# A change to a kernel

A Trainium2 kernel in raw Bass. Each change is traced through the code before it is run; then its result is given, and at the end why.

## The inputs

From the reference program:

~~~python
D_MODEL = 1024
BATCH = 1
SEQ = 256
DEPTH = 2
GRID_W = 64
CTX_LEN = 256
EPS = 1e-6
ROPE_BASE = 10000.0
QBLK = 128
HEAD_DIM = 64
SWA_HEADS = 4
SWA_KV_HEADS = 2
WINDOW = 128
DIFF_HEADS = 4
DIFF_QK_DIM = 32
DIFF_V_DIM = 64
MLA_HEADS = 4
MLA_Q_RANK = 192
MLA_KV_RANK = 128
MLA_NOPE = 64
MLA_ROPE = 32
MLA_V = 64
GDN_HEADS = 4
GDN_DK = 64
GDN_DV = 64
GDN_CONV = 5
GDN_CHUNK = 64
GDN_QKV = 2 * GDN_HEADS * GDN_DK + GDN_HEADS * GDN_DV
N_EXPERTS = 64
N_GROUPS = 8
TOPK_GROUPS = 4
TOP_K = 6
EXPERT_FF = 256
SHARED_FF = 256
ROUTED_SCALE = 2.5
MOE_BLOCK = 128
IN_SPLITS = (
    SWA_HEADS * HEAD_DIM,
    SWA_KV_HEADS * HEAD_DIM,
    SWA_KV_HEADS * HEAD_DIM,
    DIFF_HEADS * 2 * DIFF_QK_DIM,
    DIFF_HEADS * 2 * DIFF_QK_DIM,
    DIFF_HEADS * DIFF_V_DIM,
    MLA_Q_RANK,
    MLA_KV_RANK,
    MLA_ROPE,
    GDN_QKV,
    GDN_HEADS * GDN_DV,
    GDN_HEADS,
    GDN_HEADS,
    GDN_HEADS,
    GDN_HEADS,
)
IN_WIDTH = sum(IN_SPLITS)
~~~

The reference program's inputs, by name, type and shape:

~~~text
x: float32 [1, 256, 1024]
c: float32 [1, 1024]
ctx: float32 [1, 256, 1024]
c_ctx: float32 [1024]
w_ada: float32 [2, 1024, 6144]
b_ada: float32 [2, 6144]
norm1_g: float32 [2, 1024]
norm2_g: float32 [2, 1024]
w_in: float32 [2, 1024, 2672]
w_out: float32 [2, 1024, 1024]
swa_sinks: float32 [2, 4]
diff_lq1: float32 [2, 32]
diff_lk1: float32 [2, 32]
diff_lq2: float32 [2, 32]
diff_lk2: float32 [2, 32]
diff_norm_g: float32 [2, 64]
mla_q_norm_g: float32 [2, 192]
mla_kv_norm_g: float32 [2, 128]
mla_w_uq: float32 [2, 192, 384]
mla_w_ukv: float32 [2, 128, 512]
gdn_conv_w: float32 [2, 5, 768]
gdn_a_log_f: float32 [2, 4]
gdn_a_log_b: float32 [2, 4]
gdn_dt_bias_f: float32 [2, 4]
gdn_dt_bias_b: float32 [2, 4]
gdn_norm_g: float32 [2, 64]
moe_w_router: float32 [2, 1024, 64]
moe_bias: float32 [2, 64]
moe_w_gate: float32 [2, 64, 1024, 256]
moe_w_up: float32 [2, 64, 1024, 256]
moe_w_down: float32 [2, 64, 256, 1024]
shared_w_gate: float32 [2, 1024, 256]
shared_w_up: float32 [2, 1024, 256]
shared_w_down: float32 [2, 256, 1024]
final_norm_g: float32 [1024]
~~~

## The kernel

This version passes the check below. Parts that the changes do not touch are left out, as marked.

~~~python
from contextlib import ExitStack
import math
import numpy as np
import concourse.bass as bass
from concourse import mybir
from concourse.alu_op_type import AluOpType as ALU
ACT = mybir.ActivationFunctionType
AX = mybir.AxisListType
F32 = mybir.dt.float32
I32 = mybir.dt.int32
P = 128
D, KD = 1024, 1024 // P
SEQ = 256
T, NT, NLAT = 512, 4, 2
DEPTH = 2
IN_W = 2672
EPS = 1e-6
NE, TOPK, NG, TOPG = 64, 6, 8, 4
FF = 256
RING = 3
SLOT = KD * 768
# ... lines 22 to 41 left out
def loads_of(l):
    first, n = [], 0
# ... lines 44 to 102 left out
class Steps:
# ... lines 104 to 113 left out
    def done(self, engine, step, layer, *at, by=1):
        name = self.name(engine, step, layer)
        self.count[name] = self.count.get(name, 0) + by
        key = (engine, step, layer, *at)
        assert key not in self.seen, key
        self.seen[key] = self.count[name]
        return self.sem(name), by
    def after(self, engine, step, layer, *at):
        name = self.name(engine, step, layer)
        value = self.known[(engine, step, layer, *at)] if self.known else 1
        return self.sem(name), value
LATE = [(0, j, h) for j in range(3, 8) for h in range(2)] + [(1, j, h) for j in range(8) for h in range(2)]
def ring_chunks():
    late = [(l, 'half', 2 * j + h, 4 + k % 2) for k, (l, j, h) in enumerate(LATE)]
    first = ([(0, 'ada', j, j) for j in range(3)] + [(0, 'in', 3, 0), (0, 'in', 0, 1)] + late[:8] + [(0, 'in', 1, 0)]
# ... lines 129 to 133 left out
SLOT_OF, TURN_OF, BEFORE = {}, {}, {}
# ... lines 135 to 137 left out
        SLOT_OF[_l, _kind, _j] = _s
# ... lines 139 to 141 left out
def build(nc, io, out, known):
    with ExitStack() as ctx:
        st = Steps(nc, ctx, known)
        done, after = st.done, st.after
# ... lines 146 to 150 left out
        ring = sb('ring', RING * SLOT)
        x_t = sb('x_t', KD * T)
        h_t = sb('h_t', KD * T)
        rows = [sb(f'rows{l}', P) for l in range(DEPTH)]
# ... lines 155 to 167 left out
        def area(at, *dims, parts=P, dt=None):
            n = int(np.prod(dims))
            assert at + n <= ARENA, (at, n)
            v = arena[0:parts, at:at + n]
            if dt is not None:
                v = v.bitcast(dt)
            if len(dims) == 2:
                v = v.rearrange("p (a b) -> p a b", b=dims[1])
            if len(dims) == 3:
                v = v.rearrange("p (a b c) -> p a b c", b=dims[1], c=dims[2])
            return v, at + n
# ... lines 179 to 187 left out
        DZ, at = area(0, NT, 272)
        GP, at_gdn = area(at, 6, 520)
        x_rows, _ = area(at_gdn, NT, D)
        AV, at = area(at_gdn, NT, 128)
        BV, at = area(at, NT, 256)
# ... lines 193 to 202 left out
        QAT, at = area(at_qa, 2, T)
        KAT, at = area(at, T)
        RW, _ = area(at + T, 2, 768)
        RWH, _ = area(at + T, 4, 384)
        DQT, at = area(at, 2, T)
        tA, t_at = area(at_qa, 1024)
        tB, t_at = area(t_at, 1024)
        DSQ = ring[:, KD * 512:KD * 512 + NT * 4 * 64].rearrange("p (i n) -> p i n", n=64)
        DKT, at = area(at, 2, T)
        CV, _ = area(at, 6, T)
        PX = [PX3[:, q] for q in range(3)] + [area(at + 512, 512)[0]] + [ring[:, 2 * SLOT + 2048 + 512 * q:2 * SLOT + 2560 + 512 * q] for q in range(4)]
        CQT, at = area(at, 2, T, parts=96)
        CKT, at = area(at, T)
        KV, at = area(at, NT, 512)
        at_kf = at
        KF, at = area(at_kf, NT * 4, 96)
        PXT, _ = area(at_kf, 4, 512)
        SM, at = area(at, 512)
        NEGM, at = area(at, NT, 16)
        SUMS, at = area(at, NT, 16)
        RINV, at = area(at, NT, 16)
        ESINK, at = area(at, NT, 4)
        SST, at = area(at, NT, 4)
        GT, _ = area(NT * 272, NT, 768)
        at = at_gdn + 6 * T
        GQ, at = area(at, NT, 512, parts=64)
        GK, at = area(at, NT, 512, parts=64)
        at_w = at + 8 * NT * 8
        GA, at = area(ARENA - 256, NT, 8)
        GG, at = area(at, NT, 8)
        GB, at = area(at, NT, 8)
        GC, at = area(at, NT, 8)
        GN, at = area(at, NT, 8)
        GW, _ = area(at, NT * 8)
        GD, at = area(at, NT, 8)
        EG, at = area(at, NT, 8)
        EKD, at = area(at, NT, 8)
        BEG = GA
        QSQ = ring[:, 2 * SLOT:2 * SLOT + NT * 8 * 64].rearrange("p (i n) -> p i n", n=64)
        GSQ, _ = area(at_w, NT * 4, 64)
        blocks = [arena[:, q:q + 512] for q in list(range(at_gdn, at_gdn + 3072 - 511, 512)) + list(range(at_w, ARENA - 256 - 511, 512))]
        blocks += [ring[:, q:q + 512] for q in range(2 * SLOT, 3 * SLOT, 512)]
# ... lines 245 to 254 left out
        WK, at = area(0, NT, 6)
        WS, at = area(at, NT)
        VT, at = (arena[0:NE, at:at + T], at + T)
        LST, at = (arena[0:NE, at:at + T], at + T)
        LEFT, at = area(at, 1)
        COLS = NE * (T // CAP + 1)
        KEYS, at = area(at, NE, parts=NE)
        PERM, at = area(at, NE, parts=NE)
        RANKC, at = area(at, 8, parts=NE)
        MASK, at = area(at, NT, NE)
        EID, at = area(at, NE, parts=1, dt=I32)
        CODI, at = (arena[:, at:at + COLS].bitcast(I32), at + COLS)
        TOKI, at = (arena[:, at:at + COLS].bitcast(I32), at + COLS)
        cix, at = (arena[:, at:at + 3].bitcast(I32), at + 3)
        tix, at = (arena[:, at:at + 3].bitcast(I32), at + 3)
        at_sh = at
        HR, _ = area(at_sh, NT, D)
        xg, at = area(at, 3, D)
        SH1, _ = area(at + 2 * T, 2, T)
        SH2, _ = area(at + 4 * T, 2, T)
        xgT, at = area(at, 2, D)
        sg, at = area(at, 2, FF)
        hh, at = area(at, 2, FF)
        hhT, at = area(at, 2, FF)
        extra_at, fifth_at = ARENA - SLOT, ARENA - 2 * SLOT
        assert at <= fifth_at, (at, fifth_at)
        rstd2_s, at = area(fifth_at, T)
        rstd2_t, at = area(at, T)
        LG, at = area(at, NT, 64)
        CH, at = area(at, NT, 64)
        TOP8, at = area(at, NT * 8, 8)
        GSC, at = area(at, NT, 8)
        GT8, at = area(at, NT, 8)
        GIX, at = area(at, NT, 8, dt=I32)
        GIF, at = area(at, NT, 8)
        GMK, at = area(at, NT, 8)
        OHG, at = area(at, NT * 4, 8)
        E8, at = area(at, NT, 8)
        EIX, at = area(at, NT, 8, dt=I32)
        EIF, at = area(at, NT, 8)
        OH, at = area(at, NT * 6, 64)
        OH2, at = area(at, NT * 6, 64)
        VC, at = area(at, NT, 64)
# ... lines 298 to 304 stand in the diff
            if q >= 4:
                return ring[:, 2 * SLOT + (q - 4) * SLOT // 2:2 * SLOT + (q - 3) * SLOT // 2]
            return ring[:, q * SLOT:(q + 1) * SLOT]
        def chunk(l, kind, j=0):
            return slot(SLOT_OF[l, kind, j])
        def loaded(l, kind, j=0):
            return st.sem(f'slot{SLOT_OF[l, kind, j]}_loaded'), 48 * (TURN_OF[l, kind, j] + 1)
        def kview(v, n):
            return v.rearrange("p (k n) -> p k n", n=n)
        EXPERT_AFTER = {1: ('out', 1), 2: ('router', 0), 3: ('shared', 0)}
        def times_loaded(l, n):
            return l * len(range(n % SLOTS, NE, SLOTS)) + n // SLOTS + 1
        def expert_slot(l, n):
            if n % SLOTS == 4:
                return arena[:, fifth_at:fifth_at + SLOT]
            if n % SLOTS == 0:
                return arena[:, extra_at:extra_at + SLOT]
            return chunk(l, *EXPERT_AFTER[n % SLOTS])
        def expert_views(v):
            gu = v[:, 0:2 * KD * FF].rearrange("p (g k n) -> p g k n", g=2, n=FF)
            return gu, v[:, 2 * KD * FF:].rearrange("p (c n) -> p c n", n=D)
# ... lines 326 to 363 left out
        def unit_of(l, n):
            return max(u for u, first in enumerate(loads_of(l)) if first <= n)
# ... lines 366 to 370 left out
        def load_rows(queue, l):
            def row(dst, n, src):
                queue.dma_start(rows[l][dst:dst + n, :], src).then_inc(*done('DMA', 'rows.all', l, dst, by=16))
# ... lines 374 to 377 left out
            row(64, 8, r8(io['final_norm_g']))
            row(72, 8, r8(io['c'][0]))
            row(80, 8, r8(io['c_ctx']))
            row(88, 30, io['gdn_conv_w'][l].rearrange("a (k p) -> (a k) p", p=P))
        block = ctx.enter_context(nc.Block())
        @block.sync
        def _(sp):
            def load_chunk(l, kind, j):
                before = BEFORE[l, kind, j]
                if kind == 'router':
# ... lines 388 to 393 stand in the diff
                v, s = chunk(l, kind, j), st.sem(f'slot{SLOT_OF[l, kind, j]}_loaded')
                def put(dst, src):
                    sp.dma_start(dst, src).then_inc(s, 16)
                def by_rows(dst, src):
                    for k0, k1 in ((0, 3), (3, 6), (6, 8)):
                        put(dst[:, k0:k1], src[:, k0:k1])
                if kind == 'ada':
                    by_rows(kview(v, 768), io['w_ada'][l].rearrange("(k p) n -> p k n", p=P)[:, :, 768 * j:768 * j + 768])
                if kind == 'half':
                    by_rows(kview(v, 384), io['w_ada'][l].rearrange("(k p) n -> p k n", p=P)[:, :, 384 * j:384 * j + 384])
                if kind == 'in':
                    src = io['w_in'][l].rearrange("(k p) n -> p k n", p=P)
# ... lines 406 to 413 left out
                if kind == 'mla':
# ... lines 415 to 417 left out
                if kind == 'out':
                    by_rows(kview(v[:, 0:KD * 512], 512), io['w_out'][l].rearrange("(k p) n -> p k n", p=P)[:, :, 512 * j:512 * j + 512])
                if kind == 'router':
                    by_rows(kview(v[:, 0:KD * NE], NE), io['moe_w_router'][l].rearrange("(k p) n -> p k n", p=P))
                if kind == 'shared':
# ... lines 423 to 426 left out
            def freed(l, kind, j):
                return after('PE', *{'ada': ('mod.chunk', l, j), 'half': ('mod.half', l, j // 2, j % 2), 'in': ('proj.unit', l, (1, 3, 4)[j % 3], NT - 1) if j < 3 else ('proj.dqkv', l, 5),
                                     'mla': ('up.unit', l, 7), 'out': ('out.unit', l, 4 * j + 3),
                                     'router': ('rt.logits', l, tiles(l) - 1), 'shared': ('sh.down', l, KD - 1)}[kind])
            def load_expert(l, e, n, gu_sem, dn_sem):
# ... lines 432 to 434 left out
                sp.dma_start(gu[:, 0], w[0].rearrange("(p k) n -> p k n", k=KD)).then_inc(gu_sem, 16)
                sp.dma_start(gu[:, 1], w[1].rearrange("(p k) n -> p k n", k=KD)).then_inc(gu_sem, 16)
                sp.dma_start(dn, w[2].rearrange("(p k) n -> p k n", k=2)).then_inc(dn_sem, 16)
            def load_unit(l, u):
                unit, n0 = moe_units(l)[u], loads_of(l)[u]
                rows = [io[k][l] for k in ('moe_w_gate', 'moe_w_up', 'moe_w_down')]
                at_e = []
                for m, r in enumerate(unit):
                    n = n0 + m
                    if r < FIXED:
                        at_e.append([w[r] for w in rows])
                    else:
                        e = sp.value_load(EID[0:1, r:r + 1], min_val=0, max_val=NE - 1)
                        at_e.append([w[bass.ds(e, 1)].rearrange("o a b -> (o a) b") for w in rows])
                    gu, _ = expert_views(expert_slot(l, n))
                    if n >= SLOTS:
                        sp.wait_ge(m_sem(l, 'up_done'), unit_of(l, n - SLOTS) + 1)
                    elif n == 4:
                        sp.wait_ge(*after('DVE', 'rt.wts', l))
                    elif n > 0:
                        sp.wait_ge(*freed(l, *EXPERT_AFTER[n]))
                    else:
                        sp.wait_ge(*after('DVE', 'gdn.end', l))
                    for g in range(2):
                        sp.dma_start(gu[:, g], at_e[m][g].rearrange("(p k) n -> p k n", k=KD)).then_inc(st.sem(f'gu{n % SLOTS}_loaded'), 16)
                for m, r in enumerate(unit):
                    n = n0 + m
                    _, dn = expert_views(expert_slot(l, n))
                    if n >= SLOTS:
                        sp.wait_ge(m_sem(l, 'down_done'), unit_of(l, n - SLOTS) + 1)
                    sp.dma_start(dn, at_e[m][2].rearrange("(p k) n -> p k n", k=2)).then_inc(st.sem(f'dn{n % SLOTS}_loaded'), 16)
            sp.dma_start(cst[:], io['cst']).then_inc(*done('DMA', 'cst.all', 0, by=16))
            for s, name in enumerate(('x', 'ctx')):
                sp.dma_start(x_rows[:, 2 * s:2 * s + 2, :], io[name][0].rearrange("(i p) n -> p i n", p=P)
                             ).then_inc(*done('DMA', 'x.rows', 0, s, by=16))
            load_rows(sp, 0)
            for j in range(3):
                load_chunk(0, 'ada', j)
            for l in range(DEPTH):
                for lw, kind, j, _ in ring_chunks()[l][3 if l == 0 else 0:]:
                    load_chunk(lw, kind, j)
                sp.wait_ge(*after('DVE', 'rt.ids', l))
# ... lines 477 to 479 left out
                sp.wait_ge(*after('DVE', 'rt.flag', l))
                with sp.If(sp.value_load(flags[0:1, l:l + 1], min_val=0, max_val=NE * CODES) > 0):
                    with sp.Fori(0, NE) as e:
                        sp.wait_ge(m_sem(l, 'down_done'), rounds * e + n_units)
                        load_expert(l, e, 0, m_sem(l, 'more_loaded'), m_sem(l, 'more_loaded'))
                    sp.wait_ge(m_sem(l, 'down_done'), NE * rounds + n_units)
# ... lines 486 to 610 left out
        def _(pe):
            def mm(o, a, b, first=True, last=True):
                return pe.matmul(o, a, b, start=first, stop=last)
            def tr(o, a):
                return pe.transpose(o, a, ident[0:a.shape[0], 0:a.shape[0]])
            def wait(*step):
                pe.wait_ge(*after(*step))
            def squares_sum(l, norm, n):
# ... lines 619 to 621 left out
                last.then_inc(*done('PE', norm + '.sum', l))
# ... lines 623 to 630 left out
            def turn_modulation(j):
                wait('DVE', 'mod.rows', 0, j)
# ... lines 633 to 635 left out
                last.then_inc(*done('PE', 'mod.turn', 0, j))
            def modulate_half(k):
                lw, j, h = LATE[k]
                pe.wait_ge(*loaded(lw, 'half', 2 * j + h))
                if k >= 1:
                    wait('ACT', 'mod.rows', *LATE[k - 1])
# ... lines 642 to 646 left out
            def turn_half(k):
                lw, j, h = LATE[k]
                wait('ACT', 'mod.rows', lw, j, h)
# ... lines 650 to 652 left out
                last.then_inc(*done('PE', 'mod.turn', lw, j, h))
            wait('DMA', 'cst.all', 0)
            wait('DMA', 'rows.all', 0, 88)
            tr(bank[0][:, 0:118], rows[0][0:118, :]).then_inc(*done('PE', 'start.cols', 0))
            wait('DMA', 'x.rows', 0, 1)
# ... lines 658 to 663 left out
            for l in range(DEPTH):
# ... lines 665 to 669 left out
                if l == 0:
                    for j in range(3):
                        if j >= 2:
                            wait('DVE', 'mod.rows', 0, j - 2)
# ... lines 674 to 718 left out
                if l == 0:
                    turn_half(len(LATE) - 1)
                    wait('DMA', 'rows.all', 1, 88)
                    tr(bank[6][:, 384:502], rows[1][0:118, :]).then_inc(*done('PE', 'start.cols', 1))
                for k, (src, _, r, _) in enumerate(TR):
                    if k == 0:
                        wait('DVE', 'rope.a.sum', l)
# ... lines 726 to 729 left out
                    if k == 3:
                        wait('DVE', 'rope.b.sum', l)
# ... lines 732 to 760 left out
                for k, (src, _, r, _) in enumerate(TM):
                    if k == 0:
                        wait('DVE', 'rope.q.sum', l)
# ... lines 764 to 805 left out
                wait('DVE', 'att.y', l, tiles(l) - 1, 1)
# ... lines 807 to 901 left out
                last.then_inc(*done('PE', 'rt.logits', l, tiles(l) - 1))
                for i in range(tiles(l)):
                    for half in range(2):
                        if i >= 1:
                            wait('DVE' if half == 0 else 'ACT', 'rt.rows', l, i - 1, half)
                        for c in range(4):
                            last = tr(bank[2 + half][:, P * c:P * c + P], hT[:, 4 * half + c, P * i:P * i + P])
                        last.then_inc(*done('PE', 'rt.rows', l, i, half))
# ... lines 910 to 939 left out
                wait('ACT', 'rt.rows', l, tiles(l) - 1, 1)
                wait('DVE', 'rt.rows', l, tiles(l) - 1, 0)
# ... lines 942 to 1038 left out
                def tile_squares_sum(i):
                    name, to = ('fin', 0) if latent(l) else ('norm1', l + 1)
                    wait('ACT', name + '.sq', to, i)
                    for c in range(KD):
                        last = mm(bank[2][:, P * i:P * i + P], ones, SQ[:, i, P * c:P * c + P], c == 0, c == KD - 1)
                    last.then_inc(*done('PE', name + '.sum', to, i))
                wait('Pool', 'xg.diag', l)
                for i in range(tiles(l)):
                    wait('DVE', 'comb.sum', l, i, 3)
                    if i >= 2:
                        wait('DVE', 'comb.x', l, i - 2, KD - 1)
                    for c in range(KD):
# ... lines 1051 to 1057 stand in the diff
                for i in range(tiles(l) - 2, tiles(l)):
                    tile_squares_sum(i)
                wait('DVE', 'comb.x', l, tiles(l) - 1, KD - 1)
            wait('DVE', 'fin.scale', 0, KD - 1)
            for i in range(NLAT):
                for half in range(2):
                    for c in range(4):
                        last = tr(bank[2 * i + half][:, P * c:P * c + P], hT[:, 4 * half + c, P * i:P * i + P])
                    last.then_inc(*done('PE', 'fin.turn', 0, i, half))
        @block.vector
        def _(dve):
            def wait(*step):
                dve.wait_ge(*after(*step))
            def copy_out(k, dst, src, factor=1.0):
                if factor == 1.0:
                    return dve.tensor_copy(dst, src)
                return dve.tensor_scalar(dst, src, factor, None, ALU.mult)
            def tt(o, a, b, op=ALU.mult):
                return dve.tensor_tensor(o, a, b, op)
            def stt(o, a, s, b, op0=ALU.mult, op1=ALU.mult):
                return dve.scalar_tensor_tensor(out=o, in0=a, scalar=s, in1=b, op0=op0, op1=op1)
            def bcast(v, *shape):
                return v.unsqueeze(len(v.shape)).broadcast_to(tuple(shape))
            def rope(l, name, v, heads, dim, cos, sin, a, b):
# ... lines 1082 to 1091 left out
                tt(v, a, b, ALU.add).then_inc(*done('DVE', name + '.sum', l))
# ... lines 1093 to 1096 left out
            def add_bias(lw, part, m0, m1):
                md = mod_views(lw)[0]
                tt(md[:, m0:m1], bank[7 if part == 0 else 6][:, 112 * lw + 2 * m0:112 * lw + 2 * m1].rearrange("p (m g) -> p m g", g=2),
                   bcast(cols[lw][:, m0:m1], P, m1 - m0, 2), ALU.add).then_inc(*done('DVE', 'mod.bias', lw, part))
                wait('DVE', 'mod.bias', lw, part)
            def gain(lw, n):
                md, am = mod_views(lw)
                stt(am[:, n], md[:, 8 + 24 * n:16 + 24 * n], 1.0, bcast(cols[lw][:, 48 + 8 * n:56 + 8 * n], P, KD, 2), ALU.add, ALU.mult
                    ).then_inc(*done('DVE', 'mod.gain', lw, n))
            wait('PE', 'start.cols', 0)
            dve.tensor_copy(cols[0][:], bank[0][:, 0:118]).then_inc(*done('DVE', 'start.cols', 0, 0))
            for c in range(1, KD, 2):
                wait('PE', 'start.x', 0, c)
                dve.tensor_copy(xT[:, c], bank[(c + 1) % 8][:]).then_inc(*done('DVE', 'start.x', 0, c))
            for l in range(DEPTH):
# ... lines 1112 to 1116 left out
                if l == 0:
                    for j in range(3):
                        wait('PE', 'mod.chunk', 0, j)
                        if j >= 2:
                            wait('PE', 'mod.turn', 0, j - 2)
                        for half in range(2):
                            last = dve.tensor_copy(RW[:, j % 2, 384 * half:384 * half + 384], bank[2 + 2 * (j % 2) + half][:, 0:384])
                        last.then_inc(*done('DVE', 'mod.rows', 0, j))
# ... lines 1125 to 1127 left out
                if l == 0:
                    wait('PE', 'mod.turn', 0, 2)
# ... lines 1130 to 1132 left out
                def scaled(lw, c, g):
                    q = slice(SEQ * g, SEQ * g + SEQ)
                    stt(hT[:, c, q], xT[:, c, q], mod_views(lw)[1][:, 0, c, g:g + 1], rstd_t[:, q]).then_inc(*done('DVE', 'norm1.scale', lw, c, g))
# ... lines 1136 to 1150 left out
                def convolve(n):
# ... lines 1152 to 1155 left out
                    if tap == 0:
                        wait(evac_engine(c), 'proj.out', l, c)
                        last = dve.tensor_scalar(dst, src, wgt, None, ALU.mult)
# ... lines 1159 to 1162 left out
                for u in range(1, UNITS, 2):
# ... lines 1164 to 1182 left out
                    if u == 17:
                        wait('ACT', 'proj.out', l, 14)
                        wait('DVE', 'proj.out', l, 15)
                        wait('DVE', 'rope.a.sum', l)
# ... lines 1187 to 1191 left out
                        dve.tensor_copy(GT[:, n // 2, 512:768], bank[7][:, 0:256]).then_inc(*done('DVE', 'gt.out', l, n))
                if l == 0:
                    wait('PE', 'start.cols', 1)
                    dve.tensor_copy(cols[1][:], bank[6][:, 384:502]).then_inc(*done('DVE', 'start.cols', 0, 1))
# ... lines 1196 to 1203 left out
                wait('DVE', 'rope.b.sum', l)
# ... lines 1205 to 1214 left out
                for k in range(1, len(TR), 2):
                    _, dst, r, f = TR[k]
                    wait('PE', 'tr.unit', l, k)
                    copy_out(k, dst[0:r], bank[(k + 4) % 8][0:r, :], f).then_inc(*done('DVE', 'tr.out', l, k))
# ... lines 1219 to 1228 left out
                for k in range(1, len(TM), 2):
# ... lines 1230 to 1233 left out
                    copy_out(k, dst[0:r], bank[(6 + k) % 8][0:r, :], f).then_inc(*done('DVE', 'tm.out', l, k))
                lam_init = 0.8 - 0.6 * math.exp(-0.3 * l)
                wait('DMA', 'bc.all', l, 'gdn_dt_bias_b')
                tt(b[:, 516:580], b[:, 516:580], b[:, 580:644]).then_inc(*done('DVE', 'lam.prod', l))
                wait('DVE', 'lam.prod', l)
                dve.tensor_reduce(lamt[:, 0:2], b[:, 516:580].rearrange("p (a n) -> p a n", n=32), AX.X, ALU.add
                                  ).then_inc(*done('DVE', 'lam.sum', l))
# ... lines 1241 to 1243 left out
                for step in range(pairs + 4):
# ... lines 1245 to 1252 left out
                            dve.tensor_reduce(NEGM[:, i, m:m + 1], src, AX.X, ALU.max, negate=True).then_inc(*done('DVE', 'att.max', l, u))
# ... lines 1254 to 1261 left out
                                dve.tensor_reduce(RINV[:, i, m:m + 1], src, AX.X, ALU.max).then_inc(*done('DVE', 'att.rowmax', l, u))
# ... lines 1263 to 1271 left out
                            dve.tensor_copy(PXT[:, t % 4, 0:n], bank[4 + t % 2][:, 0:n]).then_inc(*done('DVE', 'att.pt', l, t))
                    u = 2 * step - 2
                    if 0 <= u < 2 * pairs and u % 16 >= 8:
# ... lines 1275 to 1281 left out
                        stt(RINV[:, i, m + 1:m + 2], RINV[:, i, m + 1:m + 2], lamt[:, 4:5], SUMS[:, i, m:m + 1]).then_inc(*done('DVE', 'att.share', l, u))
# ... lines 1283 to 1285 left out
                    if step == 1:
                        tt(GA, ga, per_tile(b[:, 652:660]), ALU.add).then_inc(*done('DVE', 'gate.a', l))
                        wait('DVE', 'gate.a', l)
                        dve.tensor_scalar(GN, GA, -1.0, None, ALU.mult).then_inc(*done('DVE', 'gate.n', l))
                        wait('DVE', 'gate.n', l)
                        tt(GN, GN, GA, ALU.min).then_inc(*done('DVE', 'gate.min', l))
                    if step == 3:
                        wait('ACT', 'gate.beta', l)
                        dve.tensor_scalar(GB, GB, 1.0, None, ALU.add).then_inc(*done('DVE', 'gate.b1', l))
# ... lines 1295 to 1297 left out
                        stt(GA, GA, 0.0, GG, ALU.max, ALU.add).then_inc(*done('DVE', 'gate.soft', l))
                        wait('DVE', 'gate.soft', l)
                        wait('ACT', 'lam.alog', l)
                        stt(GG, GA, -1.0, per_tile(NEXP)).then_inc(*done('DVE', 'gate.g', l))
                        wait('DVE', 'gate.beta', l)
                        dve.tensor_scalar(GN, GB, -1.0, None, ALU.mult).then_inc(*done('DVE', 'gate.nb', l))
                        wait('ACT', 'lam.exp', l)
                        stt(lamt[:, 4:5], lamt[:, 3:4], -lam_init, lamt[:, 2:3], ALU.add, ALU.subtract).then_inc(*done('DVE', 'lam.neg', l))
                        dve.tensor_scalar(b[:, 320:384], b[:, 320:384], 1.0 - lam_init, None, ALU.mult).then_inc(*done('DVE', 'lam.gain', l))
                    if step in (8, 9):
                        a = slice(16 * (step - 8), 16 * (step - 8) + 16)
                        wait('ACT', 'qk.sq', l, 2 * (step - 8) + 1)
                        dve.tensor_reduce(GW[:, a], QSQ[:, a, :], AX.X, ALU.add).then_inc(*done('DVE', 'qk.ss', l, step - 8))
                    if step == 11:
# ... lines 1312 to 1315 left out
                        dve.tensor_scalar(gw3[:, :, 0:4], gw3[:, :, 0:4], 64 ** -0.5, None, ALU.mult).then_inc(*done('DVE', 'qk.qscale', l))
                    i, at_step = divmod(step, 8)
                    if at_step == 2 and i < tiles(l):
                        wait('DVE', 'att.max', l, 16 * i + 3)
                        tt(ESINK[:, i, :], NEGM[:, i, 0:4], b[:, 448:452], ALU.add).then_inc(*done('DVE', 'att.sink', l, i))
                    if at_step == 5 and i < tiles(l):
                        wait('ACT', 'att.sink', l, i)
                        tt(SUMS[:, i, 0:4], SUMS[:, i, 0:4], ESINK[:, i, :], ALU.add).then_inc(*done('DVE', 'att.sum', l, i))
                        wait('DVE', 'att.sum', l, i)
# ... lines 1325 to 1340 left out
                def diff_root():
                    wait('ACT', 'dif.sq', l)
                    dve.tensor_reduce(GNS[:, 0:4 * nt], DSQ[:, 0:4 * nt, :], AX.X, ALU.add).then_inc(*done('DVE', 'dif.ss', l))
# ... lines 1344 to 1353 left out
                dve.tensor_copy(GC, bank[0][:, 0:32].rearrange("p (i n) -> p i n", n=8)).then_inc(*done('DVE', 'gc.out', l))
# ... lines 1355 to 1362 left out
                    dve.tensor_copy(GK[:, n // 2, :], bank[turn_bank(n)][0:64, :]).then_inc(*done('DVE', 'gq.out', l, n))
# ... lines 1364 to 1460 left out
                dve.tensor_reduce(GNS[:, 0:4 * nt], GSQ[:, 0:4 * nt, :], AX.X, ALU.add).then_inc(*done('DVE', 'gout.ss', l))
# ... lines 1462 to 1473 left out
                    dve.tensor_copy(YT[:, c, 0:n_tok], bank[c % 4][:, 0:n_tok]).then_inc(*done('DVE', 'yt.out', l, c))
# ... lines 1475 to 1482 left out
                for c in range(KD):
                    for g in streams:
                        q = slice(SEQ * g, SEQ * g + SEQ)
                        stt(hT[:, c, q], xT[:, c, q], am[:, 1, c, g:g + 1], rstd2_t[:, q]).then_inc(*done('DVE', 'norm2.scale', l, c, g))
                for i in range(nt):
                    wait('PE', 'rt.rows', l, i, 0)
                    dve.tensor_copy(HR[:, i, 0:512], bank[2][:]).then_inc(*done('DVE', 'rt.rows', l, i, 0))
# ... lines 1490 to 1501 left out
                tt(ch, lg, b[:, 452:516].unsqueeze(1).broadcast_to((P, nt, NE)), ALU.add).then_inc(*done('DVE', 'rt.choice', l))
# ... lines 1503 to 1508 left out
                tt(GSC[:, 0:nt], TOP8[:, 0:8 * nt, 0].rearrange("p (i g) -> p i g", g=8), TOP8[:, 0:8 * nt, 1].rearrange("p (i g) -> p i g", g=8),
                   ALU.add).then_inc(*done('DVE', 'rt.group', l))
# ... lines 1511 to 1519 left out
                dve.tensor_copy(GIF[:, 0:nt], GIX[:, 0:nt]).then_inc(*done('DVE', 'rt.gfloat', l))
# ... lines 1521 to 1530 left out
                dve.tensor_scalar(GMK[:, 0:nt], GMK[:, 0:nt], -1.0, 1e30, ALU.add, ALU.mult).then_inc(*done('DVE', 'rt.gbig', l))
                wait('DVE', 'rt.gbig', l)
                ch8 = ch.rearrange("p i (g e) -> p i g e", g=NG)
                tt(ch8, ch8, GMK[:, 0:nt].unsqueeze(3).broadcast_to((P, nt, NG, 8)), ALU.add).then_inc(*done('DVE', 'rt.masked', l))
# ... lines 1535 to 1543 left out
                dve.tensor_copy(EIF[:, 0:nt], EIX[:, 0:nt]).then_inc(*done('DVE', 'rt.efloat', l))
                wait('DVE', 'rt.efloat', l)
                for i in range(nt):
                    last = tt(OH[:, 6 * i:6 * i + 6, :], bcast(EIF[:, i, 0:TOPK], P, TOPK, NE),
                              C('experts').unsqueeze(1).broadcast_to((P, TOPK, NE)), ALU.is_equal)
# ... lines 1549 to 1552 left out
                for i in range(nt):
                    last = dve.tensor_reduce(VC[:, i, :], OH2[:, 6 * i:6 * i + 6, :].rearrange("p k e -> p e k"), AX.X, ALU.add)
                last.then_inc(*done('DVE', 'rt.vc', l))
                wait('DVE', 'rt.vc', l)
                dve.tensor_scalar(MASK[:, 0:nt], VC[:, 0:nt], 0.0, None, ALU.is_gt).then_inc(*done('DVE', 'rt.mask', l))
                shared_act(0)
                wait('PE', 'rt.vt', l)
                dve.tensor_copy(VT[:, 0:n_tok], bank[1][0:NE, 0:n_tok]).then_inc(*done('DVE', 'rt.vtout', l))
                wait('DVE', 'rt.vtout', l)
                wait('PE', 'rt.counts', l)
                stt(KEYS, bank[0][0:NE, 0:NE], float(NE), C('order')[0:NE], ALU.mult, ALU.add)
                stt(RANKC[:, 0:1], bank[0][0:NE, NE:NE + 1], float(NE), C('order_col')[0:NE], ALU.mult, ALU.add)
                dve.tensor_copy(RANKC[:, 1:2], bank[0][0:NE, NE:NE + 1]).then_inc(*done('DVE', 'rt.keys', l))
                wait('DVE', 'rt.keys', l)
                dve.tensor_scalar(KEYS, KEYS, RANKC[:, 0:1], None, ALU.is_gt).then_inc(*done('DVE', 'rt.above', l))
                wait('DVE', 'rt.above', l)
                dve.tensor_reduce(RANKC[:, 2:3], KEYS, AX.X, ALU.add).then_inc(*done('DVE', 'rt.rank', l))
                wait('DVE', 'rt.rank', l)
                dve.tensor_scalar(PERM, C('experts')[0:NE], RANKC[:, 2:3], None, ALU.is_equal).then_inc(*done('DVE', 'rt.perm', l))
                dve.tensor_scalar(RANKC[:, 3:4], RANKC[:, 2:3], float(FULL[l]), -float(HALF), ALU.is_lt, ALU.mult
                                  ).then_inc(*done('DVE', 'rt.room', l))
                wait('DVE', 'rt.room', l)
                stt(RANKC[:, 4:5], RANKC[:, 1:2], -float(HALF), RANKC[:, 3:4], ALU.add, ALU.add).then_inc(*done('DVE', 'rt.over', l))
                wait('DVE', 'rt.over', l)
                dve.tensor_scalar(LEFT[0:NE], RANKC[:, 4:5], 0.0, None, ALU.max).then_inc(*done('DVE', 'rt.left', l))
                wait('PE', 'rt.ids', l)
                dve.tensor_copy(EID, bank[0][0:1, 0:NE]).then_inc(*done('DVE', 'rt.ids', l))
# ... lines 1580 to 1586 left out
                def codes_of(columns, src, code, tok):
                    dve.tensor_scalar(CODI[:, columns], src, -1.0, float(CODES), ALU.mult, ALU.add).then_inc(*done('DVE', code, l))
                    wait('DVE', code, l)
                    dve.tensor_scalar(TOKI[:, columns], CODI[:, columns], 3, None, ALU.logical_shift_right).then_inc(*done('DVE', tok, l))
# ... lines 1591 to 1599 left out
                dve.tensor_copy(flags[:, l:l + 1], bank[0][:, NE:NE + 1]).then_inc(*done('DVE', 'rt.flag', l))
# ... lines 1601 to 1603 left out
                dve.tensor_reduce(WK[:, 0:nt].rearrange("p i k -> p (i k)"), OH2[:, 0:6 * nt], AX.X, ALU.add).then_inc(*done('DVE', 'rt.w', l))
                wait('DVE', 'rt.w', l)
                dve.tensor_reduce(WS[:, 0:nt], WK[:, 0:nt], AX.X, ALU.add).then_inc(*done('DVE', 'rt.wsum', l))
# ... lines 1607 to 1609 left out
                stt(WK[:, 0:nt], WK[:, 0:nt], 2.5, bcast(WS[:, 0:nt], P, nt, TOPK)).then_inc(*done('DVE', 'rt.wts', l))
# ... lines 1611 to 1631 left out
                with dve.If(dve.value_load(flags[0:1, l:l + 1], min_val=0, max_val=NE * CODES) > 0):
# ... lines 1633 to 1640 left out
                    dve.wait_ge(m_sem(l, 'more_turned'), 1)
                    for k in range(more):
                        last = dve.tensor_scalar(CODI[:, NE + k:NE + NE * more:more], bank[6][:, NE * k:NE * k + NE], -1.0, float(CODES),
                                                 ALU.mult, ALU.add)
                    last.then_inc(m_sem(l, 'more_codes'), 1)
                    dve.wait_ge(m_sem(l, 'more_codes'), 1)
                    dve.tensor_scalar(TOKI[:, NE:NE + NE * more], CODI[:, NE:NE + NE * more], 3, None, ALU.logical_shift_right
                                      ).then_inc(m_sem(l, 'more_codes'), 1)
                    with dve.Fori(0, NE * more) as q:
                        rows_half(n_units + q, 0)
                        inner(n_units + q, 0)
                        out_half(n_units + q, 0, 16 * q + 16 * in_slot(l, 0))
                def weigh(i):
                    wait('DMA', f'comb{i % 2}.rows', l, i)
                    wait('ACT', 'rt.first', l, i)
                    for k in range(1, 4):
# ... lines 1657 to 1663 stand in the diff
                    for c in range(KD):
                        stt(xT[:, c, q], bank[comb_bank(i, c)][:, P * (c % 4):P * (c % 4) + P], md[:, 40 + c, g:g + 1], xT[:, c, q],
                            ALU.mult, ALU.add).then_inc(*done('DVE', 'comb.x', l, i, c))
                for i in range(nt + 1):
                    if i < nt:
                        weigh(i)
                    if i >= 1:
                        add_rows(i - 1)
                if not latent(l):
                    wait('PE', 'comb.turn', l, nt - 1)
# ... lines 1674 to 1676 left out
            for c in range(KD):
                stt(hT[:, c, 0:SEQ], xT[:, c, 0:SEQ], cols[0][:, 64 + c:65 + c], rstd2_t[:, 0:SEQ]).then_inc(*done('DVE', 'fin.scale', 0, c))
            for i in range(NLAT):
                wait('PE', 'fin.turn', 0, i, 0)
                dve.tensor_copy(HR[:, i, 0:512], bank[2 * i][:]).then_inc(*done('DVE', 'fin.rows', 0, i, 0))
        @block.scalar
        def _(act):
            def wait(*step):
                act.wait_ge(*after(*step))
            def copy_out(dst, src, factor=1.0):
                return act.activation(dst, src, ACT.Copy, scale=factor)
# ... lines 1688 to 1693 left out
            def root(l, norm, n, dst):
                wait('PE', norm + '.sum', l)
                func(dst[:, 0:n], bank[6][:, 0:n], ACT.Sqrt, bias=eps, scale=1.0 / D).then_inc(*done('ACT', norm + '.root', l))
            def tile_squares(l, i):
                name, to = ('fin', 0) if latent(l) else ('norm1', l + 1)
                wait('DVE', 'comb.x', l, i, KD - 1)
                func(SQ[:, i, :].rearrange("p (c t) -> p c t", t=P), xT[:, :, P * i:P * i + P], ACT.Square).then_inc(*done('ACT', name + '.sq', to, i))
            def half_root(l, g):
                wait('PE', 'norm1.sum', l, 2 * g + 1)
                q = slice(SEQ * g, SEQ * g + SEQ)
                func(rstd_s[:, q], bank[2][:, q], ACT.Sqrt, bias=eps, scale=1.0 / D).then_inc(*done('ACT', 'norm1.root', l, g))
# ... lines 1705 to 1707 left out
            for c in range(0, KD, 2):
                wait('PE', 'start.x', 0, c)
                copy_out(xT[:, c], bank[(c + 1) % 8][:]).then_inc(*done('ACT', 'start.x', 0, c))
            for l in range(DEPTH):
# ... lines 1712 to 1731 left out
                for u in range(UNITS):
                    if u % 2 == 0:
                        if u >= 6:
                            pi, i = divmod(u - 6, NT)
                            wait('PE', 'proj.unit', l, pi, i)
                            for dst, to, at_, n in piece_parts(l, pi, i):
                                last = copy_out(*piece_views(dst, to, bank[u % 4], at_, n, i))
                        else:
                            wait('PE', 'proj.dqkv', l, u)
                            g = scan_tokens(l, u) // SEQ
                            last = copy_out(GP[:, u].rearrange("p (g n) -> p g n", g=2)[:, 0:g, 2:258],
                                            bank[u % 4][:, 0:SEQ * g].rearrange("p (g n) -> p g n", g=g))
                        last.then_inc(*done('ACT', 'proj.out', l, u))
                    if l == 0:
                        wait('PE', 'mod.half', *LATE[u])
                        if u >= 4:
                            wait('PE', 'mod.turn', *LATE[u - 4])
                        else:
                            wait('PE', 'mod.turn', 0, 2)
                        copy_out(RWH[:, u % 4, :], bank[4][:, 0:384]).then_inc(*done('ACT', 'mod.rows', *LATE[u]))
# ... lines 1752 to 1755 left out
                    if u >= 18 and u % 2 == 0:
                        n = u - 18
                        wait('PE', 'gt.unit', l, n)
                        copy_out(GT[:, n // 2, 0:512], bank[5][:]).then_inc(*done('ACT', 'gt.out', l, n))
# ... lines 1760 to 1769 left out
                for k in range(0, len(TR), 2):
                    _, dst, r, f = TR[k]
                    wait('PE', 'tr.unit', l, k)
                    if k == 0:
                        wait('DVE', 'rope.k.sum', l)
                    copy_out(dst[0:r], bank[(k + 4) % 8][0:r, :], f).then_inc(*done('ACT', 'tr.out', l, k))
# ... lines 1776 to 1780 left out
                for k in range(0, len(TM), 2):
# ... lines 1782 to 1785 left out
                    copy_out(dst[0:r], bank[(6 + k) % 8][0:r, :], f).then_inc(*done('ACT', 'tm.out', l, k))
                pairs = 8 * nt
                wait('Pool', 'kf.rope', l)
                for step in range(pairs + 2):
                    for u in turned(step - 2):
                        if 0 <= u < 2 * pairs and turned_by(turn_no(u)) == 'ACT':
# ... lines 1792 to 1795 left out
                            copy_out(PXT[:, t % 4, 0:n], bank[4 + t % 2][:, 0:n]).then_inc(*done('ACT', 'att.pt', l, t))
# ... lines 1797 to 1810 left out
                    if step == 2:
                        wait('DVE', 'lam.sum', l)
# ... lines 1813 to 1835 left out
                for n in range(0, 8, 2):
                    wait('PE', 'gq.unit', l, n)
                    copy_out(GQ[:, n // 2, :], bank[turn_bank(n)][0:64, :]).then_inc(*done('ACT', 'gq.out', l, n))
                for s, name in ACT_SCAN:
# ... lines 1840 to 1846 left out
                    for d in range(2):
# ... lines 1848 to 1854 left out
                        elif name == 'o':
                            wait('PE', 'scan.o', l, s, d)
                            last = copy_out(Y[:, i, 768:1024], o('o')[:, 0:256])
                        else:
                            wait('PE', 'scan.' + name, l, s, d)
                            last = copy_out(w[name], o(name)[:, 0:w[name].shape[-1]])
# ... lines 1861 to 1870 left out
                for c in range(0, KD, 2):
                    wait('PE', 'yt.unit', l, c)
                    copy_out(YT[:, c, 0:n_tok], bank[c % 4][:, 0:n_tok]).then_inc(*done('ACT', 'yt.out', l, c))
# ... lines 1874 to 1887 left out
                for i in range(nt):
                    wait('PE', 'rt.rows', l, i, 1)
                    copy_out(HR[:, i, 512:1024], bank[3][:]).then_inc(*done('ACT', 'rt.rows', l, i, 1))
                    wait('ACT', 'rt.rows', l, i, 1)
                    wait('DVE', 'rt.rows', l, i, 0)
                    act.dma_start(h2_rows[P * i:P * i + P, :], HR[:, i, :]).then_inc(*done('DMA', f'h2row{i % 2}.out', l, i, by=16))
# ... lines 1894 to 1896 left out
                def rows_half(e, r):
                    act.wait_ge(m_sem(l, 'xg_turned'), e + 1)
                    copy_out(xgT[:, r, 512:1024], bank[1][:]).then_inc(m_sem(l, 'xgT_act'), 1)
# ... lines 1900 to 1902 left out
                def out_half(e, r, sent):
# ... lines 1904 to 1906 left out
                    copy_out(yy[:, r, 512:1024], bank[5][:]).then_inc(m_sem(l, 'yy_act'), 1)
                def inner_rows(e, r):
                    act.wait_ge(m_sem(l, 'inner_turned'), e + 1)
                    copy_out(hhT[:, r, :], bank[3][:, 0:FF]).then_inc(m_sem(l, 'hhT_done'), 1)
                moe_walk(l, gate, rows_half, out_half, inner_rows)
                wait('DVE', 'rt.flag', l)
                n_units, more = len(moe_units(l)), len(more_starts(l))
                with act.If(act.value_load(flags[0:1, l:l + 1], min_val=0, max_val=NE * CODES) > 0):
                    with act.Fori(0, NE * more) as q:
                        rows_half(n_units + q, 0)
                        gate(n_units + q, 0)
                        inner_rows(n_units + q, 0)
                        out_half(n_units + q, 0, 16 * q + 16 * in_slot(l, 0))
                    act.wait_ge(m_sem(l, 'yy_sent0'), 16 * (in_slot(l, 0) + NE * more))
                def weigh_first(i):
# ... lines 1922 to 1948 stand in the diff
            wait('DVE', 'comb.x', DEPTH - 1, NLAT - 1, KD - 1)
            wait('PE', 'fin.sum', 0, 1)
            func(rstd2_s[:, 0:SEQ], bank[2][:, 0:SEQ], ACT.Sqrt, bias=eps, scale=1.0 / D).then_inc(*done('ACT', 'fin.root', 0))
            for i in range(NLAT):
                wait('PE', 'fin.turn', 0, i, 1)
                copy_out(HR[:, i, 512:1024], bank[2 * i + 1][:]).then_inc(*done('ACT', 'fin.rows', 0, i, 1))
                wait('ACT', 'fin.rows', 0, i, 1)
                wait('DVE', 'fin.rows', 0, i, 0)
                act.dma_start(out[0, P * i:P * i + P, :], HR[:, i, :]).then_inc(*done('DMA', 'result.out', 0, i, by=16))
            wait('DMA', 'result.out', 0, NLAT - 1)
        @block.gpsimd
        def _(pool):
            def wait(*step):
                pool.wait_ge(*after(*step))
            def tt(o, a, b, op=ALU.mult):
                return pool.tensor_tensor(o, a, b, op)
            def load_vectors(l):
                q = 0
                for name in ('mla_q_norm_g', 'mla_kv_norm_g', 'diff_norm_g', 'gdn_norm_g', 'swa_sinks', 'moe_bias',
# ... lines 1968 to 1971 left out
                    pool.dma_start(bc[l][:, q:q + n], io[name][l].partition_broadcast(P)
                                 ).then_inc(*done('DMA', 'bc.all', l, name, by=16))
# ... lines 1974 to 1981 left out
            for l in range(DEPTH):
                n_tok = P * tiles(l)
                if l > 0:
                    wait('DVE', 'comb.x', l - 1, NT - 1, KD - 1)
# ... lines 1986 to 1988 left out
                wait('DVE', 'rope.k.sum', l)
# ... lines 1990 to 1999 left out
                for s, name in POOL_SCAN:
                    for d in range(2):
# ... lines 2002 to 2008 left out
                        if name == 'cum':
                            if s > 0:
                                wait('PE', 'scan.rb', l, s - 1, d)
                            elif d == 0:
# ... lines 2013 to 2015 left out
                        elif name == 'rv':
                            if s > 0:
                                wait('PE', 'scan.x0', l, s - 1, d)
                            elif d == 0:
# ... lines 2020 to 2022 left out
                        elif name == 'rk':
                            wait('Pool', 'scan.beg', l)
                            last = tt(r[:, :, 64:128], k, four(BEG[:, i, 4 * d:4 * d + 4]))
                        elif name == 'n':
# ... lines 2027 to 2030 left out
                        elif name == 'qg':
# ... lines 2032 to 2034 left out
                        elif name == 'kdec':
# ... lines 2036 to 2039 left out
                wait('DMA', 'h2row0.out', l, tiles(l) - 2)
                wait('DMA', 'h2row1.out', l, tiles(l) - 1)
                pool.memset(xg, 0.0).then_inc(*done('Pool', 'xg.zero', l))
                wait('DVE', 'rt.vc', l)
                for i in range(tiles(l)):
                    last = tt(OH2[:, 6 * i:6 * i + 6, :], OH[:, 6 * i:6 * i + 6, :], LG[:, i, :].unsqueeze(1).broadcast_to((P, TOPK, NE)))
# ... lines 2046 to 2090 left out
                tt(DG[:, 0:tiles(l)], ident.unsqueeze(1).unsqueeze(1).broadcast_to((P, tiles(l), 2, P)),
                   WK[:, 0:tiles(l), 4:6].unsqueeze(3).broadcast_to((P, tiles(l), 2, P))).then_inc(*done('Pool', 'xg.diag', l))
# ... lines 2093 to 2104 left out
def program(nc, arrays, known):
    io = {n: nc.dram_tensor('in_' + n, a.shape, F32, kind="ExternalInput").ap() for n, a in arrays.items()}
# ... lines 2107 to 2118 left out
~~~

## The check

Each version is built for the chip and then run in the instruction-level simulator with its race detector on. The run must end, and the outputs must be finite and agree with the reference within bounds. A version can fail by a data race, a semaphore race, a deadlock, NaN or inf, wrong values, a read of memory that it has not written, or a refusal by the build. The simulator fills memory that was never written with NaN and refuses most reads of bytes that still belong to an earlier tile.

## Change 1, to the kernel above

~~~diff
--- before.py
+++ after.py
@@ -298,7 +298,8 @@
         assert at <= extra_at, (at, extra_at)
         SQ = arena[:, ARENA - 4 * D:ARENA].rearrange("p (i n) -> p i n", n=D)
         yy = h_t[:, 0:3 * D].rearrange("p (a b) -> p a b", b=D)
-        YR, at = area(at_sh, 12, D)
+        rows_at, at = area(at_sh, 12, D)
+        YR = [rows_at[:, 0:TOPK], rows_at[:, TOPK:2 * TOPK]] + [ring[:, q * SLOT:(q + 1) * SLOT].rearrange("p (k n) -> p k n", n=D) for q in (1, 2)]
         YC = h_t[:, 0:2 * D].rearrange("p (a n) -> p a n", n=D)
         DG = h_t[:, 3 * D:4 * D].rearrange("p (i k t) -> p i k t", k=2, t=P)
         def slot(q):
@@ -388,6 +389,8 @@
                     sp.wait_ge(*after('DVE', 'gdn.end', l))
                 elif before:
                     sp.wait_ge(*freed(*before))
+                elif l > 0 and (kind, j) != ('in', 3):
+                    sp.wait_ge(*after('PE', 'comb.turn', l - 1, SLOT_OF[l, kind, j] + 1))
                 elif l > 0:
                     sp.wait_ge(*after('DMA', f'comb{(NT - 1) % 2}.rows', l - 1, NT - 1))
                     sp.wait_ge(m_sem(l - 1, 'down_done'), len(moe_units(l - 1)))
@@ -1051,7 +1054,7 @@
                         o, d = bank[comb_bank(i, c)][:, P * (c % 4):P * (c % 4) + P], slice(P * c, P * c + P)
                         mm(o, YC[:, i % 2, d], ident, True, False)
                         for k in (4, 5):
-                            last = mm(o, YR[:, TOPK * (i % 2) + k, d], DG[:, i, k - 4, :], False, k == 5)
+                            last = mm(o, YR[i][:, k, d], DG[:, i, k - 4, :], False, k == 5)
                     last.then_inc(*done('PE', 'comb.turn', l, i))
                     if i >= 2:
                         tile_squares_sum(i - 2)
@@ -1657,7 +1660,7 @@
                         if k > 1:
                             wait('DVE', 'comb.sum', l, i, k - 1)
                         yc = YC[:, i % 2, :]
-                        stt(yc, YR[:, TOPK * (i % 2) + k, :], WK[:, i, k:k + 1], yc, ALU.mult, ALU.add).then_inc(*done('DVE', 'comb.sum', l, i, k))
+                        stt(yc, YR[i][:, k, :], WK[:, i, k:k + 1], yc, ALU.mult, ALU.add).then_inc(*done('DVE', 'comb.sum', l, i, k))
                 def add_rows(i):
                     wait('PE', 'comb.turn', l, i)
                     q, g = slice(P * i, P * i + P), i // NLAT
@@ -1922,27 +1925,25 @@
                     wait('DMA', f'comb{i % 2}.rows', l, i)
                     if i >= 2:
                         wait('PE', 'comb.turn', l, i - 2)
-                    copy_out(YC[:, i % 2, :], YR[:, TOPK * (i % 2), :], WK[:, i, 0:1]).then_inc(*done('ACT', 'rt.first', l, i))
+                    copy_out(YC[:, i % 2, :], YR[i][:, 0, :], WK[:, i, 0:1]).then_inc(*done('ACT', 'rt.first', l, i))
                 y_k = y_rows.rearrange("(t e) n -> t e n", e=8)
                 for i in range(nt):
                     if i == 0:
                         for r in range(RING):
                             act.wait_ge(m_sem(l, f'yy_sent{r}'), 16 * in_slot(l, r))
-                    if i >= 2:
-                        weigh_first(i - 2)
-                        wait('PE', 'comb.turn', l, i - 2)
-                    act.dma_start(YR[:, TOPK * (i % 2):TOPK * (i % 2) + TOPK, :], y_k[P * i:P * i + P, 0:TOPK, :]
-                                  ).then_inc(*done('DMA', f'comb{i % 2}.rows', l, i, by=16))
+                    act.dma_start(YR[i], y_k[P * i:P * i + P, 0:TOPK, :]).then_inc(*done('DMA', f'comb{i % 2}.rows', l, i, by=16))
                 if latent(l):
                     weigh_first(0)
                     weigh_first(1)
                     tile_squares(l, 0)
                     tile_squares(l, 1)
                 else:
+                    weigh_first(0)
+                    weigh_first(1)
+                    weigh_first(2)
                     tile_squares(l, 0)
-                    weigh_first(2)
+                    weigh_first(3)
                     tile_squares(l, 1)
-                    weigh_first(3)
                     half_root(l + 1, 0)
                     tile_squares(l, 2)
                     tile_squares(l, 3)
~~~

### Trace

**1. The diff, hunk by hunk.**
- Hunk 1: `YR` becomes a list. Entries 0 and 1 are halves of the old 12-row arena area. Entries 2 and 3 are `ring` slots 1 and 2 viewed as rows of `D`.
- Hunk 2: on SP, first-use chunks of layer 1 other than `('in', 3)` wait for `comb.turn` at tile `SLOT_OF + 1`.
- Hunk 3: the PE combine matmuls read `YR[i]`.
- Hunk 4: the DVE `weigh` reads `YR[i]`.
- Hunk 5: on ACT, `weigh_first` reads `YR[i]`. The row loads are issued for every `i` with no `weigh_first(i - 2)` or `comb.turn` wait between them. The calls to `weigh_first` move after the loop. Semaphores are still `comb{i % 2}.rows`.

**2. Shapes of the new `YR`.**
`SLOT = KD * 768 = 8 * 768 = 6144`, which equals `6 * 1024`. With `n=D` each ring view is `[128, 6, 1024]`, the same as `rows_at[:, 0:TOPK]`. The source `y_k[P * i:P * i + P, 0:TOPK, :]` is `[128, 6, 1024]`. Slot 1 spans 6144 to 12288 and slot 2 spans 12288 to 18432, inside `RING * SLOT = 18432`. No space is added, since `rows_at` is the old area.
The new operands are SBUF. PE takes `YR[i][:, k, d]` as a `[128, 128]` stationary operand, DVE and ACT read 1024 contiguous floats. These are legal. List indices go to `nt - 1 = 3` in layer 0 and 1 in layer 1. Closed.

**3. Are the ring slots free when tiles 2 and 3 are loaded?**
`expert_slot` puts experts with `n % SLOTS` in 1, 2, 3 into ring chunks, so expert weights live in slots 1 and 2 during the experts. Before `i == 0` ACT runs `act.wait_ge(m_sem(l, f'yy_sent{r}'), 16 * in_slot(l, r))` for all three `r`. Output rows can be sent only after they were evacuated from the down matmuls. The overflow branch loads with `load_expert(l, e, 0, ...)`, slot 0, which is the arena at `extra_at`, and ends with its own `yy_sent0` wait. So the weight readers precede the new writes. The send itself is on an omitted line; the printed waits carry the order. Closed by the `yy_sent` waits.

**4. Does the next layer overwrite `YR[2]` or `YR[3]` too soon?**
For slot 1 the new wait is `comb.turn` at tile 2, for slot 2 at tile 3. That pairs with `q in (1, 2)` for entries 2 and 3. Readers of `YR[2]`:
- ACT, k = 0, ends in `rt.first`.
- DVE, k = 1 to 3, after `wait('ACT', 'rt.first', l, i)`, ends in `comb.sum` 3.
- PE, k = 4, 5, after `wait('DVE', 'comb.sum', l, i, 3)`, ends in `comb.turn`.

So `comb.turn` of that tile follows all three readers. The expert matmuls are earlier on PE, and the Trainium skill's tensor-engine page says matmuls complete in program order. `('in', 3)` keeps the `comb1.rows` and `down_done` waits; in layer 0 it uses ring slot 0, which no `YR` entry uses. The layer 1 list in `ring_chunks` is left out, so its slot numbers cannot be confirmed. On the printed lines this closes.

**5. Does the new ACT order deadlock in layer 0?**
Loads 0 to 3, then `weigh_first(0)`, `(1)`, `(2)`. The last needs `comb.turn` 0, which needs `comb.sum` of tile 0 and `xg.diag`; neither waits on a later ACT step. `tile_squares(l, 0)` needs `comb.x` 0, which DVE performs after `weigh(1)`. On PE, `comb.turn` 2 needs `rt.first` 2 through `comb.sum` and also `comb.x` 0, both available; then `tile_squares_sum(0)` needs `tile_squares(0)`, next on ACT.
`weigh_first(3)` needs `comb.turn` 1, already passed. `tile_squares(1)` follows. PE does `comb.turn` 3, then `tile_squares_sum(1)`, which releases `half_root(l + 1, 0)`. No cycle.

**6. The buffers with two slots.**
`YC[:, i % 2]` is rewritten at `i = 2` only after `wait('PE', 'comb.turn', l, i - 2)` inside `weigh_first`, so the removed copy of that wait is not needed for `YC`. The removed wait was also guarding `YR` reuse, and separate `YR` entries take over that role. Buffers close.

**7. What else did the removed block order: the semaphore?**
Question: are two loads now in flight on one `comb0.rows`?
`done` adds 16 to the count by name, so for layer 0 `comb0.rows` has load 0 at a value b + 16 and load 2 at b + 32; `comb1.rows` has load 1 at b + 16 and load 3 at b + 32. (b is the layer's base; the `name` function is left out, but the parity is in the name.)

Before the change, load 2 was issued after `weigh_first(0)`, which holds `wait('DMA', 'comb0.rows', l, 0)`, and after `comb.turn` 0. So load 0's sixteen increments had all arrived, and DVE's wait on the same value had passed, before load 2 could add any.

After the change ACT issues:
- load 0, `comb0.rows` += 16
- load 1, `comb1.rows` += 16
- load 2, `comb0.rows` += 16
- load 3, `comb1.rows` += 16

with nothing between them. Then `weigh_first(0)` waits `comb0.rows >= b + 16`, and DVE's `weigh(0)` waits the same. Each load covers 128 partitions, so sixteen engines post one increment each. The Trainium skill's DMA page states that completion is not FIFO per issuing engine, and that when two DMAs in flight share one semaphore the wait for the first can pass on the second's early increments, leaving part of the first stale.

Concretely, twelve increments from load 0 and four from load 2 reach b + 16 while four engines of load 0 have not landed. Sharing the ACT queue does not order them. The same holds for `comb1.rows` with loads 1 and 3.

**8. Could another line restore the order?**
The waits of tile 0 are the first consumers of the semaphore and no second semaphore guards load 0. Other shared DMA names in the printed code are waited at their total: `x.rows` at `s = 1`, `rows.all` at 88, `h2row0.out` at `tiles(l) - 2`. Only a total wait is immune, and b + 16 is now an intermediate value. The waits for tiles 2 and 3, and SP's wait on `NT - 1`, are totals and remain sound. Layer 1 has `nt = 2`, one load per semaphore, and is unaffected. The suspicion stands.

**9. Weighing.**
The moved buffers, ring reuse, SP guard and engine order hold on the printed lines. The fault is the wait for tile 0 (and tile 1) in layer 0, which increments of two unordered DMAs can meet. It is present on every schedule as a missing order, and the actual early read of `YR[0]` is only its possible consequence. The forecast is that the race detector reports a semaphore race on `comb0.rows` (or `comb1.rows`) in layer 0.

Verdict before the run: it fails with a semaphore race (chance of passing: 8 in 100).

### Result

The version failed with a semaphore race.

~~~text
SemaphoreRace: Activation (I-18087) waits for semaphore $237 DMA_comb0_0 >= 16, which can be met by Activation (I-18082) (incremented it to 16) and also by Activation (I-18084) (incremented it to 32): on hardware the wait may pass after either.
~~~

## Trying a fix

Step 7 found it: `DMA_comb0_0` is `comb0.rows` of layer 0, so b is 0, the wait is for 16, and loads 0 and 2 count to 16 and 32. Load 2 needs load 0's full count first; load 3 likewise needs load 1's. Waiting before issue needs no new semaphore.

~~~diff
--- before.py
+++ after.py
@@ -1932,4 +1932,6 @@
                         for r in range(RING):
                             act.wait_ge(m_sem(l, f'yy_sent{r}'), 16 * in_slot(l, r))
+                    if i >= 2:
+                        wait('DMA', f'comb{i % 2}.rows', l, i - 2)
                     act.dma_start(YR[i], y_k[P * i:P * i + P, 0:TOPK, :]).then_inc(*done('DMA', f'comb{i % 2}.rows', l, i, by=16))
                 if latent(l):
~~~

Loads 2 and 3 can add increments only after all sixteen of loads 0 and 1. ACT's and DVE's earlier waits may run later, but the new increments follow those they counted, which is safe. Neither load waits for weighing or `comb.turn`, and the added waits depend only on DMAs already issued, so no cycle arises. No space or semaphore is added. The remaining risk is a hidden fault in ring reuse, where some lines are left out. Chance of passing: 88 in 100.

The patched version passed the check.

The run confirms that holding each later load back for the full count of the earlier one on its semaphore cures the fault; the patched version was not run on a chip. It gives up the overlap of load 0 with loads 2 and 3, since ACT issues in order, and of load 1 with load 3. "Load 2 needs load 0's full count first" holds only while they share a semaphore: one per load, at the load and its waits, would also do.

## Why change 1 failed

The rule is in both the message and the Trainium skill's DMA page: two DMAs in flight on one semaphore can bring it to the first one's count before that one has landed. Before the change, `weigh_first(i - 2)` stood ahead of load `i` and kept the two apart. A chip could then read `YR[0]` too early and use stale rows; not run.

The trace in hindsight. Step 7 decided it: four issues with nothing between them and parity names.

Step 8 is false in "Only a total wait is immune". An intermediate count is safe when the later increment is ordered after the wait, or after the increments that the wait counted. The kernel before the change had the first order at its intermediate count on `comb0.rows` in layer 0. The patched version has the second and passed with DVE's wait for tile 0 still at such a count. Step 8 is also false in "Other shared DMA names in the printed code are waited at their total": `loaded` waits on `slot{...}_loaded` for `48 * (TURN_OF[l, kind, j] + 1)`, which is an intermediate count wherever the slot is loaded again.

Step 5 is false in "needs `comb.turn` 1, already passed". `tile_squares(l, 0)` waits for `comb.x` of tile 0, which implies `weigh(1)` done but not `comb.turn` 1; the no-cycle finding is unharmed.

Step 4 rested on the omitted layer 1 list, step 3 on the omitted send. The failing result left step 4 open; the patched version keeps those lines of the change, and its run reported no fault there.

To carry over. When a change removes the wait that kept two DMAs on one semaphore apart, check whether both can now be in flight while a consumer waits for the first one's count; if so, give each in-flight load its own semaphore, or issue the later load only after the earlier one's full count.
